# A change to a kernel

A Trainium2 kernel in raw Bass for eight cores. Each change is traced through the code before it is run; then its result is given, and at the end why.

## The inputs

From the reference program:

~~~python
D_MODEL = 1024
BATCH = 8
SEQ = 2048
DEPTH = 1
DEC_BATCH = 128
DEC_SEQ = 8
PAST_LEN = 16384
PAGE_SIZE = 128
MIX_DIM = D_MODEL
CONV_DIM = MIX_DIM // 2
CONV_HEADS = 8
CONV_W = 3
POOL_DIM = MIX_DIM - CONV_DIM
POOL_WINDOWS = (2, 4, 8, 16)
POOL_GROUPS = len(POOL_WINDOWS)
POOL_GDIM = POOL_DIM // POOL_GROUPS
POOL_HIST = max(POOL_WINDOWS) - 1
IN_DIM = 3 * CONV_DIM + POOL_DIM
D_FF = 2816
EPS = 1e-6
kernel_name = "hybrid_conv_pool_macaron_decode_step"
def setup_inputs(seed: int = 0) -> dict:
    key = jax.random.key(seed)
    ks = jax.random.split(key, 24)
    f = jnp.float32
    nrm = lambda k, shape, s: jax.random.normal(k, shape, f) * s
    return {
        "x_prompt": nrm(ks[0], (BATCH, SEQ, D_MODEL), 1.0),
        "x_sample": nrm(ks[1], (DEC_BATCH, DEC_SEQ, D_MODEL), 1.0),
        "state_conv": nrm(ks[2], (DEC_BATCH, CONV_W - 1, CONV_DIM), 0.5),
        "state_pool": nrm(ks[3], (DEC_BATCH, POOL_HIST, POOL_DIM), 1.0),
        "norm_ffn1": 1.0 + nrm(ks[4], (D_MODEL,), 0.05),
        "ffn1_gate": nrm(ks[5], (D_MODEL, D_FF), D_MODEL ** -0.5),
        "ffn1_up": nrm(ks[6], (D_MODEL, D_FF), D_MODEL ** -0.5),
        "ffn1_down": nrm(ks[7], (D_FF, D_MODEL), D_FF ** -0.5),
        "norm_mix": 1.0 + nrm(ks[8], (D_MODEL,), 0.05),
        "w_in": nrm(ks[9], (D_MODEL, IN_DIM), D_MODEL ** -0.5),
        "conv_w": nrm(ks[10], (CONV_W, CONV_DIM), CONV_W ** -0.5),
        "pool_w": nrm(ks[11], (POOL_GROUPS, POOL_GDIM, POOL_GDIM), POOL_GDIM ** -0.5),
        "pool_scale": 1.0 + nrm(ks[12], (POOL_DIM,), 0.05),
        "w_out": nrm(ks[13], (MIX_DIM, D_MODEL), MIX_DIM ** -0.5),
        "norm_ffn2": 1.0 + nrm(ks[14], (D_MODEL,), 0.05),
        "ffn2_gate": nrm(ks[15], (D_MODEL, D_FF), D_MODEL ** -0.5),
        "ffn2_up": nrm(ks[16], (D_MODEL, D_FF), D_MODEL ** -0.5),
        "ffn2_down": nrm(ks[17], (D_FF, D_MODEL), D_FF ** -0.5),
        "norm_final": 1.0 + nrm(ks[18], (D_MODEL,), 0.05),
    }
~~~

## The kernel

This version passes the check below. Parts that the changes do not touch are left out, as marked.

~~~python
import numpy as np
from collections import namedtuple
from contextlib import ExitStack
import concourse.bass as bass
import concourse.mybir as mybir
from concourse.bass_utils import run_bass_kernel_spmd
F32 = mybir.dt.float32
BF16 = mybir.dt.bfloat16
ALU = mybir.AluOpType
AF = mybir.ActivationFunctionType
NCORES = 8
D = 1024
DFF = 2816
KC = 8
TP = 2048
TS = 128
NTOK = TP + TS
NT = 17
SSEQ = 16
ST = 8
CONVD = 512
POOLD = 512
EPS = 1e-6
WINDOWS = (2, 4, 8, 16)
NPAIR = 11
STANDARD = frozenset(range(44))
BLOCKS = [[0], [1, 2], [3, 4], [5, 6], [7, 8], [9, 10]]
NHP = 2
MIX_ORDER = [0, 1, 2, 3, 4, 5, 6, 8, 7]
GU = namedtuple("GU", "n P jj tok0 N")
PR = namedtuple("PR", "n P mat m")
VV = namedtuple("VV", "P mat")
VC = namedtuple("VC", "P mat x")
MU = namedtuple("MU", "P x")
WC = namedtuple("WC", "P mat k")
TC = namedtuple("TC", "h k")
SG = namedtuple("SG", "n P")
DN = namedtuple("DN", "m blk tt dh")
DL = namedtuple("DL", "m blk i c0 N")
SQ = namedtuple("SQ", "n tt")
HP = namedtuple("HP", "n tt gi")
TR = namedtuple("TR", "n tt p")
FN = namedtuple("FN", "n tt")
FS = namedtuple("FS", "n tt")
WARM = namedtuple("WARM", "k")
PM = namedtuple("PM", "n g pr")
CV = namedtuple("CV", "n g i")
CA = namedtuple("CA", "n g i")
TB = namedtuple("TB", "n g i")
HL = namedtuple("HL", "n g i")
PX = namedtuple("PX", "n g pr")
HI = namedtuple("HI", "n g gi")
MP = namedtuple("MP", "n g pr")
CB = namedtuple("CB", "n g i")
PW = namedtuple("PW", "n g pr")
DT = namedtuple("DT", "n g gi")
WO = namedtuple("WO", "n g ti dh")
LW = namedtuple("LW", "P pch")
LM = namedtuple("LM", "what")
LD = namedtuple("LD", "what")
GB = namedtuple("GB", "k i")
def mix_tiles(g):
    return [16] if g == 8 else [2 * g, 2 * g + 1]
def spread(core, fill, lo, hi):
    out = []
    done = 0
    for i, c in enumerate(core):
        out.append(c)
        want = 0 if i < lo else len(fill) if i >= hi - 1 else (i - lo + 1) * len(fill) // (hi - lo)
        while done < want:
            out.append(fill[done])
            done += 1
    return out + fill[done:]
def pass_tiles(h):
    return list(range(8)) if h % 2 == 0 else list(range(8, 17))
class Plan:
    def __init__(self):
# ... lines 78 to 94 left out
        for h in (0, 1):
            self.half(h)
        self.n_prod1 = self.count.get(PR, 0)
        self.last_down(1)
        self.add((LD, "zero"))
# ... lines 100 to 102 left out
    def num(self, kind):
        self.count[kind] = self.count.get(kind, 0) + 1
        return self.count[kind] - 1
    def add(self, *us):
        for u in us:
            self.put(u)
    def put(self, u):
        kind = u[0]
        if kind in (VV, VC, MU, WC, TC, WARM, LW, LM, LD, GB):
            self.units.append(kind(*u[1:]))
            return
        if kind is PR:
            P, mat, m = u[1:]
            if m == 3:
                self.seq_of[P, mat] = len(self.seq_of)
            self.units.append(PR(self.num(PR), P, mat, m))
            self.prod_of[P, mat, m] = self.count[PR]
        elif kind is GU:
            self.units.append(GU(self.num(GU), *u[1:]))
# ... lines 122 to 129 left out
            for P in u[1]:
                self.down_of[P] = self.count[DN]
        elif kind in (SQ, FS):
            self.norm_of[u[1]] = self.num(SQ)
            self.units.append(kind(self.norm_of[u[1]], u[1]))
        elif kind in (HP, FN):
            self.units.append(kind(self.norm_of[u[1]], *u[1:]))
        elif kind is TR:
            p = None
            if u[2]:
                p, self.tr = self.tr, self.tr + 1
            self.units.append(TR(self.norm_of[u[1]], u[1], p))
        else:
            self.units.append(kind(self.num(kind), *u[1:]))
    def start(self):
        def gu(q, jj):
            return (GU, 0, jj, 256 * q, 256)
        def norm(tt):
            return (SQ, tt), (HP, tt, 0)
        self.add((GB, 0, 0), (WARM, 8), *norm(0), *norm(1))
        self.add((TR, 0, True), (TR, 1, True), (WARM, 2), *norm(2))
        self.add(gu(0, 0), (SQ, 3), (HP, 3, 0), (TR, 2, True))
        self.add(gu(0, 1), (TR, 3, True), *norm(4), (LW, 1, "g"))
        self.add(gu(1, 0), *norm(5), (TR, 4, True), (LW, 1, "u"))
        self.add(gu(1, 1), (TR, 5, True), *norm(6), (LW, 0, "d"))
        self.add(gu(2, 0), (TR, 6, True), *norm(7))
        self.add(gu(2, 1), (TR, 7, True), (LW, 2, "g"))
        self.add(gu(3, 0), gu(3, 1))
    def downs(self, h, pairs):
        blk = tuple(11 * h + p for p in pairs)
        return [(DN, blk, tt, dh) for tt in pass_tiles(h) for dh in range(2)]
    def strassen(self, P):
        core = [(PR, P, 0, 3), (PR, P, 0, 4), *self.tail, (PR, P, 0, 1), (PR, P, 0, 5), (VV, P, 0), (PR, P, 0, 2),
                (PR, P, 1, 3), (PR, P, 1, 4), (PR, P, 0, 6), (PR, P, 0, 7), (VC, P, 0, 22), (VC, P, 0, 11),
                (PR, P, 1, 1), (PR, P, 1, 5), (VV, P, 1), (MU, P, 12), (PR, P, 1, 2), (MU, P, 21)]
        self.tail = [(PR, P, 1, 6), (PR, P, 1, 7), (VC, P, 1, 22), (VC, P, 1, 11)]
        return core
    def standard(self, P, tok):
        core = [(GU, P, jj, tok + 512 * k, 512) for k in range(2) for jj in range(2)]
        core[1:1] = self.tail
        self.tail = []
        return core
    def half(self, h):
        B = NPAIR * h
        tok = 128 * pass_tiles(h)[0]
        for p in range(NPAIR):
            P = B + p
            if P in STANDARD:
                core = self.standard(P, tok) if P else []
            else:
                core = self.strassen(P)
            if h % 2:
                core.append((SG, P))
            downs = self.pending
            if p % 2 and p > 1:
                downs, self.pending = downs[:12], downs[12:]
            else:
                self.pending = []
            if P == 43:
                self.finish(downs + core)
                return
            if p == 0:
                n = len([u for u in core if u[0] is not SG])
                core = spread(core[:n], downs[:11], 0, n) + core[n:] + downs[11:]
            elif p > 1 and p % 2 == 0:
                if P in STANDARD:
                    core = downs + core
                else:
                    core = spread(core, downs, 0, core.index((PR, P, 1, 5)))
            else:
                lo = 4 if p > 1 else 0
                core = spread(core, downs, lo, len(core) - 1)
            sums = []
            if p == 0 and any(B + q not in STANDARD for q in range(NPAIR)):
                i = max([k for k, u in enumerate(core) if u[0] is GU] + [-1]) + 1
                j = max(i - 4, 0)
                core[j:i] = [(TC, h, k) for k in range(3)] + core[j:i] + [(TC, h, k) for k in range(3, 5 + h % 2)]
            if P + 1 not in STANDARD and p < 10:
                sums += [(WC, P + 1, mat, k) for k in (5, 2, 1, 7, 6) for mat in range(2)]
            if p == 0:
                core = spread(core, sums, len(core) // 2, len(core) + 1)
            else:
                core = spread(core, sums, 4, len(core) - 2)
            core = spread(core, self.steps(h, p), 4, len(core) - 4)
            if P + 2 <= 43 and P not in (20, 21):
                late = [(LW, P + 2, "g"), (LW, P + 2, "u")]
                if P == 0:
                    late = [late[1], (LW, 1, "d"), (LW, 2, "d")]
                if P in STANDARD:
                    core += late
                else:
                    core.insert(next(k for k, u in enumerate(core) if u[:4] == (PR, P, 0, 5)), late[0])
                    core.insert(next(k for k, u in enumerate(core) if u[:4] == (PR, P, 1, 1)) + 1, late[1])
            if P == 20:
                core.append((LM, "early"))
            elif P == 21:
                i = 2 if P in STANDARD else next(k for k, u in enumerate(core) if u[:4] == (PR, P, 0, 5))
                core[i:i] = [(LM, "i0"), (LM, "i1")]
                core += self.tail
                self.tail = []
                core += [(LM, "i3p")]
            self.add(*core)
            blk = [b for b in BLOCKS if b[-1] == p]
            if blk:
                self.pending = self.downs(h, blk[0]) + [(LW, B + q + 3, "d") for q in blk[0]
                                                        if B + q + 3 <= 43 and B + q + 3 not in (22, 23, 24)]
    def steps(self, h, p):
        out = []
        if h == 0 and 1 <= p <= 9:
            out = [(SQ, p + 7), (HP, p + 7, 0), (TR, p + 7, False)]
        elif h == 1 and 1 <= p <= 8:
            out = [(SQ, p - 1), (HP, p - 1, 1), (TR, p - 1, False)]
            if p == 1:
                out = [(GB, 1, 1), (LD, "gbc2")] + out
        elif h == 2 and p == 0:
            out = [(SQ, 15), (HP, 14, 0), (TR, 14, False), (HP, 15, 0), (TR, 15, False)]
        elif h == 3 and 1 <= p <= 8:
            out = [(FS, p - 1), (FN, p - 1)]
            if p == 1:
                out = [(GB, 3, 1)] + out
        return out
    def finish(self, core):
        gu = [u for u in core if u[0] is GU]
        i = core.index(gu[2])
        rest = [u for u in core[i:] if u[0] is GU]
        sg = [u for u in core if u[0] is SG]
        self.add(*core[:i], *sg)
        downs = [u for u in self.downs(3, BLOCKS[-1])]
        first = downs[0:8]
        self.add(rest[0], *first[0:4], rest[1])
        order = first[4:] + downs[8:16]
        later = []
        k = 0
# ... lines 263 to 274 left out
        for i, (c0, n) in enumerate(((0, 512), (512, 256), (768, 256))):
            self.add((DL, downs[0][1], i, c0, n))
    def last_down(self, h):
        core = self.pending
        self.pending = []
        self.add(*core)
    def conv(self, g, i):
        self.cv_of[g, i] = self.count.get(CV, 0)
        self.add((CV, g, i))
    def behind(self, g, i, *kinds):
        for kind in kinds:
            self.units.append(kind(self.cv_of[g, i], g, i))
    def halo(self, g, i):
        if g != 8:
            self.units.append(HL(4 * g + i, g, i))
    def pool_in(self, g, pr):
        self.pw_of[g, pr] = self.count.get(PW, 0)
        self.add((PW, g, pr))
    def pool_copy(self, g, pr):
        self.units.append(PX(self.pw_of[g, pr], g, pr))
    def mean(self, g, gi):
        n = self.num(DT)
        self.units.extend([DT(n, g, gi), HI(n, g, gi)])
    def maps(self, g):
        n = self.count.get(PM, 0)
        self.add((PM, g, 0), (PM, g, 1))
        self.units.extend([MP(n, g, 0), MP(n + 1, g, 1)])
        self.pm_of[g] = n + 2
    def out(self, g, ti, dh):
        self.add((WO, g, ti, dh))
        self.wo_of[g] = self.count[WO]
    def mixer(self):
        for k, g in enumerate(MIX_ORDER):
# ... lines 308 to 318 left out
            if k == 0:
                self.add((LM, "o"), (LD, "mixer_in"))
            if k and not final:
                self.pool_in(g, 0)
            self.behind(g, 0, CA, TB)
            if late:
                self.add((SQ, late[0]))
            if k and not final:
                self.pool_copy(g, 0)
            self.halo(g, 1)
            self.behind(g, 0, CB)
            if k and not final:
                self.pool_in(g, 1)
            self.conv(g, 1)
# ... lines 333 to 377 left out
            self.maps(g)
            if not final and MIX_ORDER[k + 1] != 8:
                self.halo(MIX_ORDER[k + 1], 0)
            if g == 8:
# ... lines 382 to 390 left out
def build_nc():
    nc = bass.Bass("TRN2", target_bir_lowering=False)
    def din(name, shape):
        return nc.dram_tensor(name, list(shape), F32, kind="ExternalInput").ap()
    def dout(name, shape):
        return nc.dram_tensor(name, list(shape), F32, kind="ExternalOutput").ap()
# ... lines 397 to 420 left out
    xres = nc.alloc_sbuf_tensor("xres", [128, NT, D], F32)
    hT = nc.alloc_sbuf_tensor("hT", [128, KC, NTOK], BF16)
    W = nc.alloc_sbuf_tensor("wts", [128, 24 * 1024], BF16)
    TX = nc.alloc_sbuf_tensor("tx", [128, 3072], F32)
    TXS = nc.alloc_sbuf_tensor("txs", [128, 512], F32)
    AT = nc.alloc_sbuf_tensor("at", [128, 3072], F32)
    aTs = nc.alloc_sbuf_tensor("ats", [128, 3, 2, 128], BF16)
    SCR = nc.alloc_sbuf_tensor("scr", [128, 4096], F32)
    hp = nc.alloc_sbuf_tensor("hp", [128, NHP, D], BF16)
    junk = nc.alloc_sbuf_tensor("junk", [128, D], BF16)
    gbc = nc.alloc_sbuf_tensor("gbc", [128, 2, D], F32)
    stt = nc.alloc_sbuf_tensor("stt", [128, 32], F32)
    nhalf = nc.alloc_sbuf_tensor("nhalf", [128, 1], F32)
    deps = nc.alloc_sbuf_tensor("deps_t", [128, 1], F32)
    cw = nc.alloc_sbuf_tensor("cw", [128, 16], F32)
    rc = nc.alloc_sbuf_tensor("rc", [128, 16], F32)
# ... lines 437 to 440 left out
    def sbuf(k):
        return SCR[:, 512 * k:512 * k + 512]
    def scratch(P, mat):
        k = 2 * (plan.seq_of[P, 0] // 2 % 2) if mat == 0 else 6
        return sbuf(k), sbuf(k + 1)
# ... lines 446 to 462 left out
    ps = [nc.alloc_psum_tensor("ps%d" % b, [128, 512], F32) for b in range(8)]
# ... lines 464 to 466 left out
    CELL = {("p", i): 10 + i for i in range(4)}
# ... lines 468 to 470 left out
    def cell(nm, i):
        return W[:, CELL[nm, i] * 1024:(CELL[nm, i] + 1) * 1024]
    def slot_no(P, mat):
        return (2 * P + mat) % 5 if P < 22 else (2 * (P - 23) + mat) % 5
    def w_base(P, mat):
        return (10 + 2 * mat) * 1024 if P == 22 else 3584 * slot_no(P, mat)
    def raw(P, mat):
        return W[:, w_base(P, mat):w_base(P, mat) + 2048].rearrange("p (j k f) -> p j k f", j=2, k=8)
    def blkw(P, mat, k):
        return W[:, w_base(P, mat) + 512 * k:w_base(P, mat) + 512 * (k + 1)]
    def wd(P):
        return W[:, 18432 + 2048 * (P % 3):18432 + 2048 * (P % 3 + 1)].rearrange("p (j d) -> p j d", j=2)
    W_OF = {1: 4, 2: 5, 3: 0, 4: 3, 5: 6, 6: 2, 7: 1}
    W_SUM = {1: (0, 3, ALU.add, 4), 2: (2, 3, ALU.add, 5), 5: (0, 1, ALU.add, 6), 6: (0, 2, ALU.subtract, 2),
             7: (3, 1, ALU.subtract, 1)}
    W_ORDER = (5, 2, 1, 7, 6)
    def tok_blk(h, k, half):
        t0 = 128 * pass_tiles(h)[0] + 512 * half
        return hT[:, 4 * k:4 * k + 4, t0:t0 + 512]
    def rhs_of(h, m):
        if m in (1, 6, 7):
            return tx[:, (1, 6, 7).index(m), :, :]
        return {2: tok_blk(h, 0, 0), 3: tok_blk(h, 0, 1), 4: tok_blk(h, 1, 0), 5: tok_blk(h, 1, 1)}[m]
    def stat(n, j):
        return stt[:, (n % 4) * 4 + j:(n % 4) * 4 + j + 1]
    def geom(g):
        if g == 8:
            return True, TP, TS, SSEQ, ST, 15
        return False, g * 256, 256, 1, 256, 16
    def v3(ap, s):
        return ap.rearrange("p (s t) -> p s t", s=s)
    def psh(h):
        return ps[h][:, 0:256]
    def p_ext(g, gi):
        if g == 8:
            return pexts[:, gi, :].rearrange("p (s e) -> p s e", s=SSEQ)
        return pext[:, gi, :].rearrange("p (s e) -> p s e", s=1)
    def v_ext(g, n, i):
        if g == 8:
            return vexts[:, i, :].rearrange("p (s e) -> p s e", s=SSEQ)
        return vext[:, n % 2, :].rearrange("p (s e) -> p s e", s=1)
    PB = (4, 7)
# ... lines 513 to 519 left out
    LASTMIX = plan.count[CV]
# ... lines 521 to 529 left out
    TC_NO = {}
# ... lines 531 to 533 left out
    WC_NO = {}
    for u in units:
        if type(u) is WC:
            WC_NO[u.P, u.mat, u.k] = sum(1 for P, mat, k in WC_NO if mat == u.mat) + 1
    res_no = {}
    for u in units:
# ... lines 540 to 558 left out
    with ExitStack() as es:
        def sem(name):
            return es.enter_context(nc.semaphore(name))
# ... lines 562 to 569 left out
        v_v, v_c, v_mp, v_mc, v_sam = sem("v_v"), sem("v_c"), sem("v_mp"), sem("v_mc"), sem("v_sam")
        v_tc, v_wc = sem("v_tc"), sem("v_wc")
        v_cu, v_conv, v_mix, v_mean, v_gbc, v_last = (sem("v_cu"), sem("v_conv"), sem("v_mix"), sem("v_mean"),
                                                      sem("v_gbc"), sem("v_last"))
        p_iota, p_init, p_add, p_root, p_sum, p_last = (sem("p_iota"), sem("p_init"), sem("p_add"), sem("p_root"),
                                                        sem("p_sum"), sem("p_last"))
        p_w, p_wc = sem("p_w"), sem("p_wc")
# ... lines 577 to 613 left out
        def hp_slot(n):
            return hp[:, hp_no[n] % NHP, :]
        def wait_hp_free(e, n):
            k = hp_no[n] - NHP
            if k >= 0 and order_hp[k] in tr_unit:
                o = order_hp[k]
                if tr_unit[o].p is None:
                    e.wait_ge(q_tr[tr_wait[o][0]], tr_wait[o][1])
                else:
                    e.wait_ge(s_tr, tr_unit[o].p + 1)
        def wait_hT(e, n):
            if tr_unit[n].p is None:
                e.wait_ge(q_tr[tr_wait[n][0]], tr_wait[n][1])
            elif tr_unit[n].p % 2 == 0:
                e.wait_ge(a_tr, tr_unit[n].p // 2 + 1)
            else:
                e.wait_ge(v_tr, tr_unit[n].p // 2 + 1)
        def wait_used(e, P, mat):
            if mat == 2:
                e.wait_ge(s_down, plan.down_of[P])
            elif P in STANDARD:
                e.wait_ge((s_gate, s_up)[mat], plan.mul_of[P])
            else:
                e.wait_ge(s_prod, products[P, mat, 7])
            if mat < 2 and P in plan.sg_of:
                e.wait_ge(s_sample, plan.sg_of[P] + 1)
        def wait_raw(e, P, mat):
            if P == 0 and mat < 2:
                e.wait_ge(q_piece["gu"[mat], 0], 16)
                e.wait_ge(q_piece["gu"[mat], 1], 16)
            elif P == 22 and mat < 2:
                e.wait_ge(q_p22[mat], 16)
            elif mat == 2:
                e.wait_ge(q_wd[P % 3], 16 * loads_of[P, 2])
            else:
                e.wait_ge(q_ring[slot_no(P, mat)], 16 * loads_of[P, mat])
        @block.sync
        def _(e):
            def load_x(tt):
                e.dma_start(out=xres[:, tt, :], in_=xp[tt * 128:(tt + 1) * 128, :] if tt < 16 else xs[:, :]).then_inc(
                    q_x[tt], 16)
            def load_gbc(k, i, g_ap):
                e.dma_start(out=gbc[:, i, :], in_=g_ap.partition_broadcast(128)).then_inc(q_gbc[k], 16)
# ... lines 657 to 704 left out
        def _(e):
            def load(src, dst, done):
                e.dma_start(out=dst, in_=src.rearrange("j p f -> p j f")).then_inc(done, 16)
            def cells(c0, n):
                return W[:, c0 * 1024:(c0 + n) * 1024].rearrange("p (j f) -> p j f", j=n)
            def piece(pch, j):
                mat = "gu".index(pch)
                load(ffn_w[0][mat][j:j + 1], W[:, w_base(0, mat) + 1024 * j:w_base(0, mat) + 1024 * (j + 1)].rearrange(
                    "p (j f) -> p j f", j=1), q_piece[pch, j])
            def pair_load(P, mat):
                p = P % NPAIR
                src = ffn_w[P // 22][mat][2 * p:2 * p + 2]
                if mat == 2:
                    load(src, wd(P), q_wd[P % 3])
                else:
                    load(src, W[:, w_base(P, mat):w_base(P, mat) + 2048].rearrange("p (j f) -> p j f", j=2),
                         q_p22[mat] if P == 22 else q_ring[slot_no(P, mat)])
            def root(n):
                e.wait_ge(a_sq, n + 1)
                e.tensor_tensor(out=stat(n, 1), in0=stat(n, 0), in1=deps[:, :], op=ALU.add).then_inc(p_add, 1)
                e.wait_ge(p_add, n + 1)
                e.tensor_tensor(out=stat(n, 2), in0=stat(n, 1), in1=nhalf[:, :], op=ALU.pow).then_inc(p_root, 1)
            e.iota(iot[:, :], [[1, 128]], base=0, channel_multiplier=-1,
                   allow_small_or_imprecise_dtypes=True).then_inc(p_iota, 1)
            e.memset(nhalf[:, :], -0.5).then_inc(p_init, 1)
            e.memset(deps[:, :], float(D) * EPS).then_inc(p_init, 1)
            e.iota(rc[:, :], [[1, 16]], base=1, channel_multiplier=0,
                   allow_small_or_imprecise_dtypes=True).then_inc(p_init, 1)
            e.wait_ge(p_init, 3)
            root(0)
# ... lines 735 to 743 left out
            for u in units:
# ... lines 745 to 791 left out
                elif type(u) is WC and u.mat == 0:
                    a, b, op, o = W_SUM[u.k]
                    wait_raw(e, u.P, 0)
                    if u.k in (6, 7):
                        e.wait_ge(p_wc, WC_NO[u.P, 0, 2 if u.k == 6 else 5])
                    e.tensor_tensor(out=blkw(u.P, 0, o), in0=blkw(u.P, 0, a), in1=blkw(u.P, 0, b),
                                    op=op).then_inc(p_wc, 1)
                elif type(u) is PW:
                    sample, tok0, N, S, T, H = geom(u.g)
                    L = H + T
                    for gi in (2 * u.pr, 2 * u.pr + 1):
# ... lines 803 to 807 left out
                        if sums:
                            e.wait_ge(p_sum, sums)
                        lo, sh, k = 0, 1, 0
                        while 2 * sh < w:
                            e.tensor_tensor(out=bufs[k % 2][:, :, lo + sh:L], in0=cur[:, :, lo + sh:L],
                                            in1=cur[:, :, lo:L - sh], op=ALU.add).then_inc(p_sum, 1)
                            sums += 1
                            e.wait_ge(p_sum, sums)
                            cur = bufs[k % 2]
                            lo, sh, k = lo + sh, 2 * sh, k + 1
# ... lines 818 to 836 left out
        def _(e):
# ... lines 838 to 841 left out
            for u in units:
                if type(u) in (SQ, FS):
# ... lines 844 to 851 left out
                    e.activation(out=junk[:, :], in_=xres[:, u.tt, :], func=AF.Square,
                                 accum_out=stat(u.n, 0)).then_inc(a_sq, 1)
                elif type(u) is TR and u.p is not None and u.p % 2 == 0:
                    e.wait_ge(s_tr, u.p + 1)
                    e.activation(out=hT[:, :, u.tt * 128:(u.tt + 1) * 128],
                                 in_=ps[tr_bank[0]][:, :].bitcast(BF16).rearrange("p (a b) -> p a b", a=KC),
                                 func=AF.Copy).then_inc(a_tr, 1)
                elif type(u) is GU:
# ... lines 860 to 864 left out
                    if u.P == 22:
                        e.wait_ge(s_map, plan.count[PM])
                        e.wait_ge(v_mean, plan.count[DT])
                    e.activation(out=sbuf(4 + u.n % 2)[:, 0:u.N], in_=ps[2 * (u.n % 2)][:, 0:u.N],
                                 func=AF.Silu).then_inc(a_silu, 1)
                    standard_before += 1
                elif type(u) is PR and u.m in (3, 4):
                    q = plan.seq_of[u.P, u.mat]
                    S = q // 2
# ... lines 874 to 878 left out
                    if u.P in (23, 24):
                        e.wait_ge(q_st[3], 16)
                        e.wait_ge(v_mix, LASTMIX)
                    e.activation(out=scratch(u.P, u.mat)[u.m - 3], in_=ps[2 * u.mat + u.m - 3][:, :],
                                 func=AF.Copy).then_inc(a_copy, 1)
                elif type(u) is PR and u.mat == 0 and u.m in (5, 2):
                    S = plan.seq_of[u.P, 0] // 2
# ... lines 886 to 889 left out
                    if standard_before:
                        e.wait_ge(v_mul, standard_before)
                    e.activation(out=sbuf(4 + x), in_=ps[x][:, :], func=AF.Silu).then_inc(a_s12, 1)
                    if x:
                        strassen_before = 2 * S + 2
# ... lines 895 to 899 left out
                elif type(u) is SG:
# ... lines 901 to 903 left out
                    if u.P >= 33:
                        e.wait_ge(s_out, plan.count[WO])
                    e.activation(out=sgs[:, :], in_=ps[4][:, 0:256], func=AF.Silu).then_inc(a_sam, 1)
                elif type(u) is HL:
                    n = plan.cv_of[u.g, u.i]
# ... lines 909 to 916 left out
                elif type(u) is CV:
                    N = geom(u.g)[2]
# ... lines 919 to 922 left out
                elif type(u) is TB:
                    sample, tok0, N, S, T, H = geom(u.g)
                    Bb = Bsbs[u.n % 2][:, 0:N]
                    tb = tbufs[u.n % 2][:, 0:N]
# ... lines 927 to 934 left out
                    e.activation(out=v3(tb, S), in_=ve[:, :, 2:2 + T], func=AF.Copy,
                                 scale=cw[:, u.i * 3 + 2:u.i * 3 + 3]).then_inc(a_tb, 1)
                    if not sample:
                        e.activation(out=vhalo[:, u.i, :], in_=ve[:, 0, T:T + 2], func=AF.Copy).then_inc(a_keep, 1)
                elif type(u) is PX:
                    sample, tok0, N, S, T, H = geom(u.g)
                    e.wait_ge(s_pin, u.n + 1)
                    for gi in (2 * u.pr, 2 * u.pr + 1):
# ... lines 943 to 948 left out
                        c0 = (gi % 2) * 256
                        e.activation(out=p_ext(u.g, gi)[:, :, H:H + T], in_=v3(ps[PB[u.pr]][:, c0:c0 + N], S),
                                     func=AF.Copy).then_inc(a_pext, 1)
                elif type(u) is HI and u.g != 8:
# ... lines 953 to 955 left out
                elif type(u) is MP:
                    N = geom(u.g)[2]
# ... lines 958 to 961 left out
                    for gi in (2 * u.pr, 2 * u.pr + 1):
                        c0 = (gi % 2) * 256
                        e.activation(out=mixT[:, mb, 4 + gi, 0:N], in_=ps[PB[u.pr]][:, c0:c0 + N], func=AF.Copy,
                                     scale=cw[:, 12 + gi:13 + gi]).then_inc(a_map, 1)
                elif type(u) is DL:
# ... lines 967 to 979 left out
        def _(e):
# ... lines 981 to 988 left out
            def wait_aT(P):
                if P - 3 in plan.down_of:
                    e.wait_ge(s_down, plan.down_of[P - 3])
                if P in (22, 23, 24):
                    e.wait_ge(q_st[0], 16)
                    e.wait_ge(q_st[1], 16)
            for u in units:
# ... lines 996 to 999 left out
                elif type(u) is HP:
# ... lines 1001 to 1003 left out
                    e.scalar_tensor_tensor(out=hp_slot(u.n), in0=xres[:, u.tt, :], scalar=stat(u.n, 2),
                                           in1=gbc[:, u.gi, :], op0=ALU.mult, op1=ALU.mult).then_inc(v_norm, 1)
                elif type(u) is TR and u.p is not None and u.p % 2 == 1:
                    e.wait_ge(s_tr, u.p + 1)
                    e.tensor_copy(out=hT[:, :, u.tt * 128:(u.tt + 1) * 128],
                                  in_=ps[tr_bank[1]][:, :].bitcast(BF16).rearrange("p (a b) -> p a b", a=KC)
                                  ).then_inc(v_tr, 1)
                elif type(u) is GU:
                    t0 = u.tok0 % 1024
                    e.wait_ge(a_silu, u.n + 1)
                    e.wait_ge(s_up, u.n + 1)
                    wait_aT(u.P)
                    e.tensor_tensor(out=aT[:, u.P % 3, u.jj, t0:t0 + u.N], in0=sbuf(4 + u.n % 2)[:, 0:u.N],
                                    in1=ps[2 * (u.n % 2) + 1][:, 0:u.N], op=ALU.mult).then_inc(v_mul, 1)
                elif type(u) is TC:
                    tiles = [t for t in pass_tiles(u.h) if u.k == 5 or t < 16]
# ... lines 1020 to 1033 left out
                    if u.k == 5:
                        b1, b2 = hT[:, 0:4, TP:NTOK], hT[:, 4:8, TP:NTOK]
                        e.tensor_tensor(out=txs[:, 0, :, :], in0=b1, in1=b2, op=ALU.subtract)
                        e.tensor_tensor(out=txs[:, 1, :, :], in0=b2, in1=b1, op=ALU.subtract).then_inc(v_tc, 1)
                    else:
# ... lines 1039 to 1041 left out
                        e.tensor_tensor(out=out, in0=in0, in1=in1, op=op).then_inc(v_tc, 1)
                elif type(u) is WC and u.mat == 1:
                    a, b, op, o = W_SUM[u.k]
                    wait_raw(e, u.P, 1)
                    if u.k in (6, 7):
                        e.wait_ge(v_wc, WC_NO[u.P, 1, 2 if u.k == 6 else 5])
                    e.tensor_tensor(out=blkw(u.P, 1, o), in0=blkw(u.P, 1, a), in1=blkw(u.P, 1, b),
                                    op=op).then_inc(v_wc, 1)
                elif type(u) is VV:
                    q = plan.seq_of[u.P, u.mat]
                    s3 = scratch(u.P, u.mat)[0]
                    e.wait_ge(p_w, q + 1)
                    e.wait_ge(s_prod, products[u.P, u.mat, 1])
                    e.tensor_tensor(out=s3, in0=s3, in1=ps[4][:, :], op=ALU.add).then_inc(v_v, 1)
                elif type(u) is VC:
                    q = plan.seq_of[u.P, u.mat]
# ... lines 1058 to 1063 left out
                    buf = s4 if u.x == 22 else s3
                    e.tensor_tensor(out=buf, in0=s3, in1=ps[2 * u.mat + (u.x == 22)][:, :],
                                    op=ALU.subtract).then_inc(v_c, 1)
                    if u.mat == 1:
                        S = q // 2
# ... lines 1069 to 1073 left out
                elif type(u) is MU:
                    S = plan.seq_of[u.P, 1] // 2
# ... lines 1076 to 1079 left out
                    wait_aT(u.P)
                    e.tensor_tensor(out=aT[:, u.P % 3, j, t0:t0 + 512], in0=sbuf(4 + x), in1=ps[2 + x][:, :],
                                    op=ALU.mult).then_inc(v_mp, 1)
                elif type(u) is SG:
# ... lines 1084 to 1086 left out
                    e.tensor_tensor(out=aTs[:, u.P % 3, :, :], in0=sgs[:, :].rearrange("p (j t) -> p j t", j=2),
                                    in1=ps[4][:, 256:512].rearrange("p (j t) -> p j t", j=2),
                                    op=ALU.mult).then_inc(v_sam, 1)
                elif type(u) is DN:
                    xs_ = xres[:, u.tt, u.dh * 512:(u.dh + 1) * 512]
                    e.wait_ge(s_down, u.m + 1)
                    e.scalar_tensor_tensor(out=xs_, in0=ps[bank_of[u]][:, 0:512], scalar=0.5, in1=xs_, op0=ALU.mult,
                                           op1=ALU.add).then_inc(v_res, 1)
                elif type(u) is FN:
# ... lines 1096 to 1103 left out
                elif type(u) is CA:
                    sample, tok0, N, S, T, H = geom(u.g)
                    ve = v_ext(u.g, u.n, u.i)
                    if sample:
# ... lines 1108 to 1114 left out
                elif type(u) is CB:
                    sample, tok0, N, S, T, H = geom(u.g)
                    ve = v_ext(u.g, u.n, u.i)
                    Bb = Bsbs[u.n % 2][:, 0:N]
# ... lines 1119 to 1131 left out
                elif type(u) is DT:
                    sample, tok0, N, S, T, H = geom(u.g)
                    w = WINDOWS[u.gi]
                    pe_ = p_ext(u.g, u.gi)
# ... lines 1136 to 1139 left out
                    first = u.g == 0
                    ins = e.scalar_tensor_tensor(out=v3(dT[:, u.gi, 0:N], S), in0=fin, scalar=1.0 / w,
                                                 in1=pe_[:, :, H:H + T], op0=ALU.mult, op1=ALU.subtract)
                    if first:
                        ins.then_inc(v_init, 1)
                        e.wait_ge(v_init, 2 * u.gi + 3)
                        e.tensor_tensor(out=fin[:, 0, 0:w - 1], in0=fin[:, 0, 0:w - 1], in1=rc[:, 0:w - 1],
                                        op=ALU.mult).then_inc(v_init, 1)
                        e.wait_ge(v_init, 2 * u.gi + 4)
                        ins = e.tensor_tensor(out=dT[:, u.gi, 0:w - 1], in0=fin[:, 0, 0:w - 1],
                                              in1=pe_[:, 0, H:H + w - 1], op=ALU.subtract)
                    ins.then_inc(v_mean, 1)
                elif type(u) is WO:
                    xs_ = xres[:, mix_tiles(u.g)[u.ti], u.dh * 512:(u.dh + 1) * 512]
                    e.wait_ge(s_out, u.n + 1)
                    e.tensor_tensor(out=xs_, in0=ps[bank_of[u]][:, 0:512], in1=xs_, op=ALU.add).then_inc(v_res, 1)
                elif type(u) is DL:
                    xs_ = xres[:, 16, u.c0:u.c0 + u.N]
                    e.wait_ge(s_down, u.m + 1)
                    e.scalar_tensor_tensor(out=xs_, in0=ps[bank_of[u]][:, 0:u.N], scalar=0.5, in1=xs_, op0=ALU.mult,
                                           op1=ALU.add).then_inc(v_last, 1)
                    e.wait_ge(v_last, 1 + 2 * u.i)
# ... lines 1162 to 1169 left out
        def _(e):
            def warm(k):
                for _ in range(8 * k):
                    e.matmul(ps[5][:, 0:128], lhsT=idb[:, :], rhs=idb[:, :], start=True, stop=True)
            def wait_down_weights(blk):
                for P in blk:
                    wait_raw(e, P, 2)
            strassen = 0
            standard = 0
            samples = 0
            last_q = {}
            e.wait_ge(s_id, 2)
            for u in units:
                if type(u) is WARM:
                    warm(u.k)
                elif type(u) is TR and u.p is not None:
                    e.wait_ge(v_norm, hp_no[u.n] + 1)
                    if u.p >= 2:
                        if u.p % 2 == 0:
                            e.wait_ge(a_tr, u.p // 2)
                        else:
                            e.wait_ge(v_tr, u.p // 2)
                    pst = ps[tr_bank[u.p % 2]][:, :].bitcast(BF16)
                    for kc in range(KC):
                        ins = e.transpose(out=pst[:, kc * 128:(kc + 1) * 128],
                                          in_=hp_slot(u.n)[:, kc * 128:(kc + 1) * 128], identity=idb[:, :])
                    ins.then_inc(s_tr, 1)
                elif type(u) is GU:
                    norms = norm1_no if u.P < 22 else norm2_no
                    if u.jj == 0:
                        for tt in range(u.tok0 // 128, (u.tok0 + u.N) // 128):
                            wait_hT(e, norms[tt])
                    for mat, done, freed in ((0, s_gate, a_silu), (1, s_up, v_mul)):
                        bank = 2 * (u.n % 2) + mat
                        if u.P == 0:
                            e.wait_ge(q_piece["gu"[mat], u.jj], 16)
                        elif u.jj == 0:
                            wait_raw(e, u.P, mat)
                        if u.n >= 2:
                            e.wait_ge(freed, u.n - 1)
                        if u.n % 2 in last_q:
                            e.wait_ge(v_c, 2 * last_q[u.n % 2] + 2)
                        if GU1 <= u.n < GU1 + 2:
                            e.wait_ge(a_c, LASTMIX)
                            e.wait_ge(a_b, LASTMIX)
                            e.wait_ge(v_cu, LASTMIX)
                        for kc in range(KC):
                            ins = e.matmul(ps[bank][:, 0:u.N], lhsT=raw(u.P, mat)[:, u.jj, kc, :],
                                           rhs=hT[:, kc, u.tok0:u.tok0 + u.N], start=(kc == 0), stop=(kc == KC - 1))
                        ins.then_inc(done, 1)
                    standard += 1
                elif type(u) is PR:
                    q = plan.seq_of[u.P, u.mat]
                    h = u.P // NPAIR
                    bank = {3: 2 * u.mat, 5: 2 * u.mat, 7: 2 * u.mat, 4: 2 * u.mat + 1, 2: 2 * u.mat + 1,
                            6: 2 * u.mat + 1, 1: 4}[u.m]
                    if u.m in (3, 4):
                        wait_raw(e, u.P, u.mat)
                    else:
                        e.wait_ge((p_wc, v_wc)[u.mat], WC_NO[u.P, u.mat, u.m])
                    if u.m in (1, 6, 7, 3, 4):
                        e.wait_ge(v_tc, TC_NO[h, {1: 0, 6: 1, 7: 2, 3: 3, 4: 4}[u.m]])
                    if u.m in (3, 4):
                        if u.mat in last_q:
                            e.wait_ge(v_c, 2 * last_q[u.mat] + 2)
                        e.wait_ge(a_silu, standard)
                        e.wait_ge(v_mul, standard)
                    elif u.m == 1:
                        if q:
                            e.wait_ge(v_v, q)
                        else:
                            e.wait_ge(a_tr, 4)
                        if samples:
                            e.wait_ge(v_sam, samples)
                        if u.P >= 22:
                            e.wait_ge(a_map, 4 * len(MIX_ORDER))
                        strassen += 1
                        last_q[u.mat] = q
                    elif u.m in (5, 2):
                        e.wait_ge(a_copy, 2 * q + (1 if u.m == 5 else 2))
                    elif u.mat == 0:
                        e.wait_ge(a_s12, q + (1 if u.m == 7 else 2))
                    else:
                        e.wait_ge(v_mp, q - 1 + (1 if u.m == 7 else 2))
                    for k in range(4):
                        ins = e.matmul(ps[bank][:, :],
                                       lhsT=blkw(u.P, u.mat, W_OF[u.m])[:, 128 * k:128 * (k + 1)],
                                       rhs=rhs_of(h, u.m)[:, k, :], start=(u.m in (3, 4, 1) and k == 0),
                                       stop=(u.m in (7, 6, 1) and k == 3))
                    ins.then_inc(s_prod, 1)
                elif type(u) is SG:
                    norms = norm1_no if u.P < 22 else norm2_no
                    wait_hT(e, norms[16])
                    if strassen:
                        e.wait_ge(v_v, strassen)
                    if samples:
                        e.wait_ge(v_sam, samples)
                    if u.P >= 22:
                        e.wait_ge(a_map, 4 * len(MIX_ORDER))
                    B1, B2 = hT[:, 0:4, TP:NTOK], hT[:, 4:8, TP:NTOK]
                    if u.P not in STANDARD:
                        e.wait_ge(v_tc, TC_NO[u.P // NPAIR, 5])
                    for mat in range(2):
                        if u.P in STANDARD:
                            wait_raw(e, u.P, mat)
                        else:
                            e.wait_ge((p_wc, v_wc)[mat], WC_NO[u.P, mat, 2])
                            e.wait_ge((p_wc, v_wc)[mat], WC_NO[u.P, mat, 5])
                        for j in range(2):
                            c0 = 256 * mat + 128 * j
                            for kc in range(KC):
                                if u.P in STANDARD:
                                    w, t = raw(u.P, mat)[:, j, kc, :], hT[:, kc, TP:NTOK]
                                elif kc < 4:
                                    w, t = blkw(u.P, mat, (0, 3)[j]), txs[:, j, kc, :]
                                    w = w[:, 128 * kc:128 * (kc + 1)]
                                else:
                                    w, t = blkw(u.P, mat, (6, 5)[j]), (B2, B1)[j][:, kc - 4, :]
                                    w = w[:, 128 * (kc - 4):128 * (kc - 3)]
                                ins = e.matmul(ps[4][:, c0:c0 + 128], lhsT=w, rhs=t, start=(kc == 0),
                                               stop=(kc == KC - 1))
                    ins.then_inc(s_sample, 1)
                    samples += 1
                elif type(u) in (DN, DL):
                    tt = 16 if type(u) is DL else u.tt
                    c0, n = (u.c0, u.N) if type(u) is DL else (512 * u.dh, 512)
                    if tt == 16:
                        e.wait_ge(v_sam, plan.sg_of[u.blk[-1]] + 1)
                    else:
                        for P in u.blk:
                            if P in STANDARD:
                                e.wait_ge(v_mul, plan.mul_at[P, tt])
                            else:
                                e.wait_ge(v_mc, plan.seq_of[P, 1] + 1)
# ... lines 1304 to 1309 left out
                    for k, (P, j) in enumerate(mm):
                        if tt == 16:
                            a = aTs[:, P % 3, j, :]
                        else:
                            a = aT[:, P % 3, j, tt % 8 * 128:(tt % 8 + 1) * 128]
                        ins = e.matmul(ps[bank_of[u]][:, 0:n], lhsT=a, rhs=wd(P)[:, j, c0:c0 + n], start=(k == 0),
                                       stop=(k == len(mm) - 1))
                    ins.then_inc(s_down, 1)
                elif type(u) is CV:
                    sample, tok0, N, S, T, H = geom(u.g)
                    for tt in mix_tiles(u.g):
                        if u.i == 0:
                            wait_hT(e, normm_no[tt])
                    for j, nm in enumerate(("C", "u", "B")):
# ... lines 1324 to 1332 left out
                        else:
                            was = c - 4
                            e.wait_ge((a_c, v_cu, a_b)[was % 3], was // 3 + 1)
                        for kc in range(KC):
                            ins = e.matmul(psh(h)[:, 0:N], lhsT=cell(nm, u.i)[:, 128 * kc:128 * (kc + 1)],
                                           rhs=hT[:, kc, tok0:tok0 + N], start=(kc == 0), stop=(kc == KC - 1))
                        ins.then_inc(s_cub, 1)
                elif type(u) is PW:
                    sample, tok0, N, S, T, H = geom(u.g)
                    if u.n < 2:
                        e.wait_ge(q_mixp, 16)
# ... lines 1344 to 1351 left out
                    for gi in (2 * u.pr, 2 * u.pr + 1):
                        c0 = (gi % 2) * 256
                        for kc in range(KC):
                            ins = e.matmul(ps[PB[u.pr]][:, c0:c0 + N], lhsT=cell("p", gi)[:, 128 * kc:128 * (kc + 1)],
                                           rhs=hT[:, kc, tok0:tok0 + N], start=(kc == 0), stop=(kc == KC - 1))
                    ins.then_inc(s_pin, 1)
                elif type(u) is PM:
                    sample, tok0, N, S, T, H = geom(u.g)
                    if u.n == 0:
                        e.wait_ge(q_pool, 16)
                    e.wait_ge(v_mean, dt_no[u.g, 2 * u.pr + 1] + 1)
                    e.wait_ge(a_pext, 4 * mixbase[u.g] + 2 * u.pr + 2)
                    for gi in (2 * u.pr, 2 * u.pr + 1):
                        c0 = (gi % 2) * 256
                        ins = e.matmul(ps[PB[u.pr]][:, c0:c0 + N], lhsT=poolw[:, gi, :], rhs=dT[:, gi, 0:N], start=True,
                                       stop=True)
                    ins.then_inc(s_map, 1)
                elif type(u) is WO:
                    mb = mixbase[u.g] % 2
# ... lines 1371 to 1377 left out
                    for c in range(8):
                        ins = e.matmul(ps[bank_of[u]][:, 0:512], lhsT=mixT[:, mb, c, u.ti * 128:(u.ti + 1) * 128],
                                       rhs=cell("o", c)[:, u.dh * 512:(u.dh + 1) * 512],
                                       start=(c == 0), stop=(c == 7))
                    ins.then_inc(s_out, 1)
    return nc
_NC_CACHE = {}
def kernel(x_prompt, x_sample, state_conv, state_pool,
# ... lines 1386 to 1390 left out
    def by_column(w):
        w = f32(w)
        return np.ascontiguousarray(w.reshape(KC, 128, w.shape[1] // 128, 128).transpose(2, 1, 0, 3)).reshape(-1, 128, D)
    def by_row(w):
        return f32(w).reshape(-1, 128, D)
# ... lines 1396 to 1403 left out
    def by_channel(s, width):
        s = s.reshape(SSEQ, -1, 4, 128).transpose(3, 2, 0, 1)
        s = np.pad(s, ((0, 0), (0, 0), (0, 0), (0, width - s.shape[3])))
        return np.ascontiguousarray(s).reshape(128, 4 * SSEQ * width)
    in_maps = []
    for c in range(NCORES):
# ... lines 1410 to 1414 left out
        in_maps.append(m)
    if "nc" not in _NC_CACHE:
        _NC_CACHE["nc"] = build_nc()
    nc = _NC_CACHE["nc"]
# ... lines 1419 to 1432 left out
~~~

## The check

Each version is built for the chip and then run in the instruction-level simulator with its race detector on. The run must end, and the outputs must be finite and agree with the reference within bounds. A version can fail by a data race, a semaphore race, a deadlock, NaN or inf, wrong values, a read of memory that it has not written, or a refusal by the build. The simulator fills memory that was never written with NaN and refuses most reads of bytes that still belong to an earlier tile. The race detector takes semaphore waits and drains, with what follows from them, as order. Queue order serves between TensorE's matmuls and transposes, except in the row-tile case below; on another engine it does not order a compute instruction's write after an earlier compute instruction's read, whatever the distance. It also counts as data races, when nothing orders them, two engines on one PSUM bank and 32-partition quadrant, reads included; two matmuls from different row tiles of one tiling mode into one bank and quadrant; and two Pool instructions in which different Q7 cores both read or both write the same 16 partitions, the cores being counted from each operand's start partition. A wait on an engine's compute instruction covers its earlier compute instructions. Most reads of SBUF or PSUM bytes last written under another tensor's name are refused, padding included.

## Change 1, to the kernel above

~~~diff
--- before.py
+++ after.py
@@ -23,7 +23,7 @@
 EPS = 1e-6
 WINDOWS = (2, 4, 8, 16)
 NPAIR = 11
-STANDARD = frozenset(range(44))
+STANDARD = frozenset((0, 11, 22, 33, 43))
 BLOCKS = [[0], [1, 2], [3, 4], [5, 6], [7, 8], [9, 10]]
 NHP = 2
 MIX_ORDER = [0, 1, 2, 3, 4, 5, 6, 8, 7]
@@ -1255,7 +1255,7 @@
                         ins = e.matmul(ps[bank][:, :],
                                        lhsT=blkw(u.P, u.mat, W_OF[u.m])[:, 128 * k:128 * (k + 1)],
                                        rhs=rhs_of(h, u.m)[:, k, :], start=(u.m in (3, 4, 1) and k == 0),
-                                       stop=(u.m in (7, 6, 1) and k == 3))
+                                       stop=(k == 3), skip_group_check=True)
                     ins.then_inc(s_prod, 1)
                 elif type(u) is SG:
                     norms = norm1_no if u.P < 22 else norm2_no
~~~

### Trace

1. Hunk one cuts `STANDARD` from all 44 pairs to 0, 11, 22, 33, 43. The other 39 take `strassen(P)`: `PR`, `VV`, `VC`, `MU`, `WC`, `TC` units appear, with banks 0-4, `SCR` scratch, `tx`, `txs`, in-place `hT` blocks, weight ring slots, and semaphores v_tc, v_wc, p_wc, p_w, s_prod, a_copy, a_s12, v_mp, v_c. Hunk two sets `stop=(k == 3)` on every product and passes `skip_group_check=True`.

2. Hunk two. Does an early `stop` spoil a later product in the same bank? The Trainium skill's PSUM page says `last_mm` has no observable effect, so bits survive until the next `first_mm`. Products 5, 7, 2, 6 have `start` False and add. The read of a partial sum (`a_copy` after products 3 and 4) is ordered: products 5 and 2 do `e.wait_ge(a_copy, 2 * q + (1 if u.m == 5 else 2))`. The flags are sound.

3. Algebra. With blocks A11=0, A12=1, A21=2, A22=3, `W_SUM` gives M1, M2 and M5 weights, and negated M6 (0-2) and M7 (3-1). Bank 2·mat holds M3, then M3+M5 = C12, then M3+M5-M7. Bank 2·mat+1 holds M4, then M4+M2 = C21, then M4+M2-M6. `VV` adds M1 to s3, apparently after Pool adds s4 (the Pool lines are left out). `VC` then gives C22 and C11. This is Strassen, so product 3 must be A11(B12-B22) and product 4 A22(B21-B11).

4. Where do those two differences live? `TX` has 3072 fp32 = 6144 bf16 per partition, exactly three 4x512 blocks, used for m 1, 6, 7. For m 3 and 4, `rhs_of` returns `tok_blk(h, 0, 1)` and `tok_blk(h, 1, 0)`, which are slices of `hT`. PE waits `v_tc` for `TC_NO[h, 3]` and `TC_NO[h, 4]` first. The operand line of `TC` is left out, but for the sum in step 3 to be right those `hT` bytes must be overwritten with differences.

5. Weight ring. Slot `(2P+mat)%5` times 3584 ends at 17920 elements, below `wd` at 18432. The load of P+2 "g" reuses the slot of (P-1, 1), whose product 7 sits in the tail issued before (P,0,1); the load is inserted at (P,0,5), later. "u" reuses (P, 0) and is inserted after (P,1,1), behind (P,0,7). No cycle appears there.

6. GU banks after Strassen. GU counts: pair 0 gives n=0..7, 11 gives 8..11, 22 gives 12..15, 33 gives 16..19, 43 gives 20..23. The first GU of each is even, hence banks 0 and 1, while the tail it precedes uses banks 2 and 3. `e.wait_ge(v_c, 2 * last_q[u.n % 2] + 2)` holds the first GU back until VC has read the bank, closing that question.

7. Standard pairs against overwritten `hT`. For p == 0 the insertion puts TC 3 and 4 after the last GU: `core[j:i] + [(TC, h, k) for k in range(3, 5 + h % 2)]`. So pairs 0, 11, 22 and 33 read raw tokens. Is raw `hT` needed later within a half? TR rewrites tiles for the mixer and for FFN2, and the sample units of Strassen pairs use `txs` with `TP:NTOK` untouched. Only pair 43 remains: it is standard, and last in half 3.

8. Pair 43. `standard(43, 1024)` makes GUs at tok0 1024 and 1536. PE computes with `rhs=hT[:, kc, u.tok0:u.tok0 + u.N]`. For tok0 1024, kc 0-3 are B11 but kc 4-7 are `tok_blk(3, 1, 0)`, now B21-B11. The result is A11·B11 + A12·(B21-B11), where A11·B11 + A12·B21 is wanted. For tok0 1536, kc 0-3 hold B12-B22, equally wrong. Both j, gate and up are hit.

9. Could something restore `hT`? `half`, `steps` and `strassen` are printed whole: TC is emitted only at p == 0, and h=3 steps are FS, FN and GB, with no TR. `finish` issues `self.add(*core[:i], *sg)`, the first two GUs, ahead of its left-out lines. GU on PE has no `v_tc` wait. Parts of `__init__` are unseen. Host weights cannot compensate: tokens 1024-1535 would need blocks (A11+A12, A12) and 1536-2047 (A11, A11+A12), and the all-standard version passed with plain weights.

10. Size. Pair 43 is one eleventh of half 3's FFN2 features for 1024 prompt tokens. A difference of two normalised blocks stays finite, so nothing becomes NaN. An error of several percent in half the prompt rows is well above bf16 noise.

11. Weighing. Races in unseen waits (Pool's `p_w`, left-out TC waits, mixer reuse of `SCR`) are possible but not shown. Refusal of the accumulation flags is addressed by `skip_group_check`. The pair-43 read of differenced tokens is certain on every schedule from the printed lines, so the forecast is a completed run with wrong values.

Verdict before the run: it gives wrong values (chance of passing: 14 in 100).

### Result

The version deadlocked.

~~~text
DeadlockException: Deadlock detected!
simulate(): machine quiescent with 5 timeline(s) still parked — deadlock:
  Core 0: PE waits for DVE, DVE waits for PE.
  Core 0: PE is stuck at I-9698 (EventSemaphore, just after kernel.py:1217): v_mc (Sem135) is 18 and must be >= 20. DVE I-4547 (TensorTensor, kernel.py:1072) would add 1, but comes 13 instructions after I-4534, where DVE is stuck; 59 more instructions would add to it.
  Core 0: DVE is stuck at I-4534 (EventSemaphore, just before kernel.py:1093): s_down (Sem103) is 80 and must be >= 81. PE I-9705 (Matmult, kernel.py:1315) would add 1, but comes 7 instructions after I-9698, where PE is stuck; 328 more instructions would add to it.
  Core 0: ACT is stuck at I-2035 (EventSemaphore, just before kernel.py:868): s_gate (Sem101) is 9 and must be >= 10. PE I-9774 (Matmult, kernel.py:1217) would add 1, but comes 76 instructions after I-9698, where PE is stuck; 14 more instructions would add to it.
  Core 0: PL is stuck at I-540 (EventSemaphore, just before kernel.py:707): s_down (Sem103) is 80 and must be >= 96. PE I-9705 (Matmult, kernel.py:1315) would add 1, but comes 7 instructions after I-9698, where PE is stuck; 328 more instructions would add to it.
  Core 0: SP is stuck at I-88 (EventSemaphore, just before kernel.py:673): v_norm (Sem130) is 17 and must be >= 18. DVE I-4723 (TensorScalarPtr, kernel.py:1004) would add 1, but comes 189 instructions after I-4534, where DVE is stuck; 49 more instructions would add to it.
~~~

## Trying a fix

PE needs `v_mc` 20 and it is 18; DVE needs `s_down` 81 and it is 80. Blocks up to `[7, 8]` make 80 downs, so the stuck one is the first of `[9, 10]`; pair 10 has `seq_of[P, 1]` 19. Hunk one makes pair 10 Strassen, leaving its mat 1 `VC` units in `tail`. At pair 11 `spread(..., 0, n)` puts a `DN` after the first GU, before that tail. PE cannot pass the `DN` to issue products 6 and 7; DVE cannot reach the `VC`s. Pair 33 repeats this. The fill must start after core index 4. Separately, steps 7 to 9 hold: pair 43 reads differenced `hT`. Sums 5 and 2 supply weights A11+A12 and A21+A22, avoiding a lossy restoration.

~~~diff
--- before.py
+++ after.py
@@ -191,5 +191,5 @@
             if p == 0:
                 n = len([u for u in core if u[0] is not SG])
-                core = spread(core[:n], downs[:11], 0, n) + core[n:] + downs[11:]
+                core = spread(core[:n], downs[:11], 4, n) + core[n:] + downs[11:]
             elif p > 1 and p % 2 == 0:
                 if P in STANDARD:
@@ -205,6 +205,6 @@
                 j = max(i - 4, 0)
                 core[j:i] = [(TC, h, k) for k in range(3)] + core[j:i] + [(TC, h, k) for k in range(3, 5 + h % 2)]
-            if P + 1 not in STANDARD and p < 10:
-                sums += [(WC, P + 1, mat, k) for k in (5, 2, 1, 7, 6) for mat in range(2)]
+            if (P + 1 not in STANDARD or P == 42) and p < 10:
+                sums += [(WC, P + 1, mat, k) for k in ((5, 2) if P == 42 else (5, 2, 1, 7, 6)) for mat in range(2)]
             if p == 0:
                 core = spread(core, sums, len(core) // 2, len(core) + 1)
@@ -1208,4 +1208,6 @@
                         if u.n >= 2:
                             e.wait_ge(freed, u.n - 1)
+                        if u.P == 43:
+                            e.wait_ge((p_wc, v_wc)[mat], WC_NO[u.P, mat, (5, 2)[u.jj]])
                         if u.n % 2 in last_q:
                             e.wait_ge(v_c, 2 * last_q[u.n % 2] + 2)
@@ -1215,5 +1217,8 @@
                             e.wait_ge(v_cu, LASTMIX)
                         for kc in range(KC):
-                            ins = e.matmul(ps[bank][:, 0:u.N], lhsT=raw(u.P, mat)[:, u.jj, kc, :],
+                            w = raw(u.P, mat)[:, u.jj, kc, :]
+                            if u.P == 43 and kc // 4 == u.tok0 // 512 % 2:
+                                w = blkw(u.P, mat, (6, 5)[u.jj])[:, 128 * (kc % 4):128 * (kc % 4 + 1)]
+                            ins = e.matmul(ps[bank][:, 0:u.N], lhsT=w,
                                            rhs=hT[:, kc, u.tok0:u.tok0 + u.N], start=(kc == 0), stop=(kc == KC - 1))
                         ins.then_inc(done, 1)
~~~

With eight core units the first `DN` now follows index 4, the last `VC` of the tail, so PE and DVE no longer wait for each other. For pair 43, (A11+A12)·B11 + A12·(B21-B11) is the wanted product, and likewise for the other token half and for the second row of blocks. The sums lie in blocks 5 and 6 of a 3584-element slot, so `SG` still reads raw blocks 0 to 3. Waits in the left-out lines remain the main risk. Chance of passing: 69 in 100.

The patched version passed the check.

The run bears out the deadlock's cause, and the patch cures it; the patched version was not run on a chip. In pairs 11 and 33 no downs now stand between the first GU and the end of the tail, which belongs to pairs 10 and 32. That `hT` holds differences rests on left-out `TC` operand lines, but the passing values agree: the summed weights are right only with differences. The pair-43 hunks were not run apart from the start 4, so neither part is proven alone.

## Why change 1 failed

The rule comes from the code: a unit's wait must not precede, in the same queue, work that the awaited count depends on. A chip would hang too, since the waits are unsatisfiable whatever the timing, a cause the Trainium skill's hang page lists. In the passing kernel `self.tail` was always empty, and DN waited on `v_mul` (`v_sam` for tile 16), whose units came earlier. For pair 43, weights must match the form in which `hT` holds the tokens.

The trace in hindsight. No step visited `core = spread(core[:n], downs[:11], 0, n) + core[n:] + downs[11:]`. Step 6 placed the tail after pair 11's first GU but checked only bank reuse, and step 5's "No cycle appears there" covers only the weight ring. That the downs stay behind the tail of the pair they read was assumed. Running `spread` for n = 8 and 11 downs, beside `e.wait_ge(v_mc, plan.seq_of[P, 1] + 1)`, shows DN ahead of the tail before any run.

Step 11's forecast of a completed run was therefore wrong, and so was its ranking. Step 8's finding on pair 43 holds, but its wrong values were never seen: the simulator stopped in pair 11. The patched version no longer has that fault, because pair 43 uses the sums where `kc // 4 == u.tok0 // 512 % 2`.

To carry over. When a change lets a schedule mix two unit types and defers the end of one unit into the next, run the interleaving by hand at each transition, engine by engine: a consumer's wait must not stand, in its engine's queue, ahead of work that the awaited count depends on, directly or through another engine.
